# A change to a kernel

A Trainium2 kernel in raw Bass. Each change is traced through the code before it is run; then its result is given, and at the end why.

## The inputs

From the reference program:

~~~python
D_MODEL = 1024
BATCH = 1
SEQ = 256
DEPTH = 2
GRID_W = 64
CTX_LEN = 256
HEAD_DIM = 64
N_Q_HEADS = 8
N_KV_HEADS = 2
Q_PER_KV = N_Q_HEADS // N_KV_HEADS
ATTN_WIDTH = N_Q_HEADS * HEAD_DIM
KV_WIDTH = N_KV_HEADS * HEAD_DIM
N_FOURIER_GROUPS = 8
FOURIER_GROUP_DIM = 64
FOURIER_WIDTH = N_FOURIER_GROUPS * FOURIER_GROUP_DIM
MIX_WIDTH = ATTN_WIDTH + FOURIER_WIDTH
IN_WIDTH = ATTN_WIDTH + 2 * KV_WIDTH + FOURIER_WIDTH
WINDOW = 128
BLOCK = 128
FFN_HIDDEN = -(-8 * D_MODEL // (3 * 256)) * 256
ROPE_THETA = 10000.0
ROPE_PAIRS_PER_AXIS = HEAD_DIM // 4
RMS_EPS = 1e-6
N_MOD = 6
NEG_INF = -1e30
CHUNK = 64
D_RWKV = D_MODEL // 2
RWKV_HEAD = 64
RWKV_HEADS = D_RWKV // RWKV_HEAD
LORA_W = 64
LORA_A = 64
LORA_V = 32
LORA_G = 160
RWKV_GN_EPS = 64e-5
D_MLSTM = D_MODEL // 2
MLSTM_HEADS = 4
MLSTM_HEAD = D_MLSTM // MLSTM_HEADS
CONV_W = 4
MLSTM_NORM_EPS = 1e-5
D_FF = ((8 * D_MODEL // 3 + 255) // 256) * 256
NORM_EPS = 1e-6
HALF = 0.5
N_GATE = 2 * D_MODEL
def setup_inputs(seed=0):
    out = dict(first_inputs(seed))
    for name, value in second_inputs(seed + 1).items():
        if name != "x":
            out[name + "_2"] = value
    return out
def setup_inputs(seed=0):
    import zlib
    import numpy as np
    out = dict(_drawn_inputs(seed))
    spreads = {}
    factors = {'sink': 8.0,
     'rw_w_up_2': 4.106,
     'rw_a0_2': 3.311,
     'rw_k_k_2': 4.796,
     'rw_k_a_2': 2.863,
     'rw_gn_w_2': 3.502,
     'rw_gn_b_2': 7.171,
     'vres_bias_2': 62.32,
     'ml_conv_b_2': 8.0,
     'ml_i_bias_2': 64.0,
     'ml_norm_w_2': 3.248,
     'vres_down_2': 8.0,
     'vres_up_2': 8.0,
     'ffn2_norm_2': 3.263}
    for name, (base, spread) in spreads.items():
        noise = np.random.default_rng([zlib.crc32(name.encode()), seed]).standard_normal(out[name].shape)
        drawn = base * np.exp(spread * noise) if base else spread * noise
        out[name] = __import__('jax').numpy.asarray(drawn.astype(out[name].dtype))
    for name, factor in factors.items():
        out[name] = (out[name] * factor).astype(out[name].dtype)
    return out
~~~

## The kernel

This version passes the check below. Parts that the changes do not touch are left out, as marked.

~~~python
from contextlib import ExitStack
import numpy as np
import concourse.bass as bass
from concourse import mybir
F32 = mybir.dt.float32
F32R = mybir.dt.float32r
ALU = mybir.AluOpType
ACT = mybir.ActivationFunctionType
AX_X = mybir.AxisListType.X
P = 128
D = 1024
T = 256
KD = D // P
# ... lines 14 to 18 left out
QT = 4
CHUNK = 64
NC_ = T // CHUNK
UNITS = QT * NC_
# ... lines 23 to 44 left out
    at, out = 0, {}
# ... lines 46 to 67 left out
def constants():
# ... lines 69 to 116 left out
    side = lambda part, where: np.concatenate([part[n] for n in where], 1).astype(np.float32)
    return side(c1, C1), side(c2, C2)
class Steps:
    def __init__(self, names):
        self.place = {n: i + 1 for i, n in enumerate(names)}
        self.count = len(names)
    def at(self, name, rnd):
        return rnd * self.count + self.place[name]
def program(nc, wa, wd, c1_in, c2_in, vec_in, small_in, four_in, x_in, ctx_in, out):
    with ExitStack() as ctx:
# ... lines 127 to 130 left out
        ring_a = sb("ring_a", 2, 2, KD, P)
# ... lines 132 to 155 left out
        ps = ctx.enter_context(nc.psum_tensor("ps", [P, 8, 512], F32))
# ... lines 157 to 226 left out
        ya, yb = gg, bhc
        inv_norm = tmp[0:8, 3, :]
        umix = work[:, 6 * QT * T:8 * QT * T].rearrange("p (a b) -> p a b", b=T)
        a_loaded = [sem("a_loaded0"), sem("a_loaded1")]
        d_loaded = [sem("d_loaded0"), sem("d_loaded1")]
        a_used, d_used = sem("a_used"), sem("d_used")
# ... lines 233 to 252 left out
        rw_v, rw_a, rw_p, vres_v, vres_a, vres_p, lev_v, lev_a, lev_p, lev_g, ch_v, ch_a, ch_p = (
            sem(n) for n in ("rw_v", "rw_a", "rw_p", "vres_v", "vres_a", "vres_p", "lev_v", "lev_a", "lev_p", "lev_g",
                             "ch_v", "ch_a", "ch_p"))
        ml_v, ml_a, ml_p = (sem(n) for n in ("ml_v", "ml_a", "ml_p"))
# ... lines 257 to 260 left out
        br_ready, br_part, br_free = (sem(n) for n in ("br_ready", "br_part", "br_free"))
        RV = Steps(["diff", "mix", "kk", "kq", "lw", "scan", "ka", "kp", "rkr", "rnmax", "rn", "l0", "kkn", "b", "bon",
                    "kt", "bh", "kh", "rt", "khc", "bhc", "at", "x1", "xt1", "x", "xt", "mrt", "mt", "art",
                    "s1", "ym", "yc", "yq", "s2", "yr", "yn", "gn", "gb", "ya"])
# ... lines 265 to 271 left out
        CV = Steps(["dec", "nu", "s"])
        MVS = Steps(["c0", "c1", "c2", "c3", "mn", "lf", "F", "g", "M", "fm", "nm", "hc"]
                    + [f"{n}{j}" for j in range(QT) for n in ("rec", "hs", "yb")])
# ... lines 275 to 286 left out
        split_id = {key: i for i, key in enumerate(k for k in order if k[0] in ("pre_ffn", "ffn1", "mix", "ffn2"))}
        n_two, onto_id = {}, {}
        for i, key in enumerate(order):
# ... lines 290 to 312 left out
        for l in range(LAYERS):
            base = A_B2[l] + FT
            stages += [(f"ffn{3 + 2 * l}", A_B2[l], FT, 3 + 2 * l),
                       (f"proj2{l}", base, PROJ2, None), (f"br{l}", base + PROJ2, BR2, None),
                       (f"out2{l}", base + PROJ2 + BR2, OUT2, None),
                       (f"ffn{4 + 2 * l}", base + PROJ2 + BR2 + OUT2, FT, 4 + 2 * l)]
        chunk0, n = {}, 0
        for name, _, count, _ in stages:
            chunk0[name] = n
# ... lines 322 to 330 left out
        def ada_chunk(g):
            name = [m for m, _ in ada_parts if ada_from[m] <= g][-1]
            return chunk0[f"ada{name}"] + g - ada_from[name]
# ... lines 334 to 338 left out
        def wait(eng, semaphore, value, i=None, step=2):
# ... lines 340 to 343 left out
        def gates_at(what, i):
# ... lines 345 to 348 left out
            return [GATES + 2 * len(LEVELS) + (i if what == "chunk" else NC_ + i)]
# ... lines 350 to 353 left out
        def shift_of(l, part, which):
            return lambda k: mod[:, l * NMOD + part * KD + k, which:which + 1]
# ... lines 356 to 361 left out
        def _(sp):
            def load_a(c, slot, src, wait=True):
                if wait:
                    sp.wait_ge(a_used, c - 1)
                sp.dma_start(ring_a[:, slot].rearrange("p a b c -> p (a b c)"), src).then_inc(a_loaded[slot], 16)
# ... lines 367 to 370 left out
            for name, first, count, call in stages:
                c0 = chunk0[name]
# ... lines 373 to 409 left out
        def _(pool):
# ... lines 411 to 421 left out
            for l in range(LAYERS):
# ... lines 423 to 425 left out
                def rest_t(t, i=None):
                    n, c = l * NT2 + t, chunk0[f"proj2{l}"] + t // 2
                    wait(pool, t_hi_ready, n + 1, i, 4)
                    for part in range(2):
                        k = slice(part * KD // 2, (part + 1) * KD // 2)
                        done = t_half if part == 0 else a_used if last_of_chunk(t) else t_even
                        nc.gpsimd.tensor_tensor(t_lo[:, t % 2, k], ring_a[:, c % 2, t % 2, k],
# ... lines 433 to 445 left out
        def _(act):
# ... lines 447 to 476 left out
            def round_a(call, f, i=None):
                c, t = chunk0[f"ffn{call}"] + f, call * FT + f
# ... lines 479 to 481 left out
                for part in range(2):
                    nc.scalar.copy(w_hi[:, f % 2, part], ring_a[:, c % 2, part]).then_inc(hi_a, 1)
# ... lines 484 to 518 left out
            def tile_ready(stage, i):
                if i % 2:
                    act.wait_ge(a_used, chunk0[stage] + i // 2 + 1)
# ... lines 522 to 571 left out
            def ada(g):
# ... lines 573 to 575 left out
                else:
                    act.wait_ge(a_used, ada_chunk(g) + 1)
# ... lines 578 to 632 left out
            for l in range(LAYERS):
# ... lines 634 to 637 left out
                c0 = chunk0[f"proj2{l}"]
                def round_t(t, i=None):
# ... lines 640 to 643 left out
                    nc.scalar.copy(t_hi[:, t % 2], ring_a[:, c % 2, t % 2]).then_inc(t_hi_ready, 1)
# ... lines 645 to 649 left out
                else:
                    act.wait_ge(br_free, KD * l)
# ... lines 652 to 735 left out
                act.wait_ge(ml_v, MVS.at("c3", l))
# ... lines 737 to 749 left out
                act.wait_ge(ml_v, MVS.at("hc", l))
# ... lines 751 to 753 left out
                nc.scalar.activation(yb, ps[:, 2:4, :].rearrange("p a (b t) -> p (a b) t", t=T), ACT.Sqrt,
# ... lines 755 to 765 left out
                for c in range(NC_):
                    step = l * NC_ + c
# ... lines 768 to 782 left out
                act.wait_ge(br_free, (l + 1) * KD)
# ... lines 784 to 788 left out
        def _(dve):
# ... lines 790 to 804 left out
            def gains(done, chunks, which):
                dve.wait_ge(ada_free, chunks)
                parts = [(1, "pre_mix", 1.0), (2, "post_mix", 0.0), (4, "pre_ffn", 1.0), (5, "post_ffn", 0.0)]
                for l, i in which:
                    part, name, plus = parts[i]
                    v0, v1 = V[f"{name}{l}"]
                    ins = nc.vector.scalar_tensor_tensor(
                        gain[:, l, i], mod[:, l * NMOD + part * KD:l * NMOD + (part + 1) * KD, :], plus,
# ... lines 813 to 846 left out
            def rest_a(call, f, i=None):
                c, t = chunk0[f"ffn{call}"] + f, call * FT + f
                for part in range(2):
                    n = 2 * t + part + 1
                    dve.wait_ge(hi_a, n if i is None else i * 4 + n)
                    ins = nc.vector.tensor_tensor(w_lo[:, f % 2, part], ring_a[:, c % 2, part],
                                                  w_hi[:, f % 2, part].bitcast(F32), ALU.subtract)
                ins.then_inc(a_used, 1)
# ... lines 855 to 938 left out
            for l in range(LAYERS):
# ... lines 940 to 969 left out
                for which in ([0, 1] if l == 0 else [0]):
# ... lines 971 to 976 left out
                    dve.wait_ge(a_used, chunk0[f"ffn{2 * l + which}"])
# ... lines 978 to 998 left out
            for l in range(LAYERS):
# ... lines 1000 to 1078 left out
                for tap in range(4):
                    if tap:
                        dve.wait_ge(ml_v, MVS.at(f"c{tap - 1}", l))
# ... lines 1082 to 1089 left out
                    ins.then_inc(ml_v, 1)
                def m(name):
                    dve.wait_ge(ml_v, MVS.at(name, l))
                dve.wait_ge(ml_p, MP.at("if", l))
                dve.wait_ge(ml_a, MA.at("ln", l))
                nc.vector.tensor_scalar(row_f, ps[0:4, 6, T:2 * T], vcol(f"fb{l}", 0)[0:4], 0.0, ALU.add, ALU.min)\
                    .then_inc(ml_v, 1)
                m("mn")
                nc.vector.tensor_tensor(row_g, row_f, row_m, ALU.subtract).then_inc(ml_v, 1)
                m("lf")
                ones_row = const("one")[0:4].to_broadcast([4, T])
                nc.vector.tensor_tensor_scan(row_f, ones_row, row_g, 0.0, ALU.mult, ALU.add).then_inc(ml_v, 1)
                m("F")
                nc.vector.scalar_tensor_tensor(row_g, ps[0:4, 6, 0:T], vcol(f"ib{l}", 0)[0:4], row_f,
                                               ALU.add, ALU.subtract).then_inc(ml_v, 1)
                m("g")
                nc.vector.tensor_tensor_scan(row_m, ones_row, row_g, 0.0, ALU.mult, ALU.max).then_inc(ml_v, 1)
                m("M")
                nc.vector.tensor_tensor(row_f, row_f, row_m, ALU.add).then_inc(ml_v, 1)
                m("fm")
                nc.vector.tensor_scalar(row_m, row_m, -1.0, None, ALU.mult).then_inc(ml_v, 1)
                def masked(dst, bank, mask):
                    return nc.vector.tensor_tensor(
                        dst.rearrange("p j (c t) -> p j c t", t=CHUNK),
                        ps[:, bank:bank + 2, :].rearrange("p b (j c t) -> p (b j) c t", c=NC_, t=CHUNK),
                        const(mask)[:, None, None, :].to_broadcast([P, QT, NC_, CHUNK]), ALU.mult)
# ... lines 1116 to 1166 left out
                nc.vector.scalar_tensor_tensor(hc, wide(0), -1.0 / P, hN, ALU.mult, ALU.add).then_inc(ml_v, 1)
                next_level(0)
                def standardise(j):
                    nc.vector.reciprocal(yb[:, j, :], yb[:, j, :]).then_inc(ml_v, 1)
                    m(f"rec{j}")
                    nc.vector.tensor_tensor(hc[:, j, :], hc[:, j, :], yb[:, j, :], ALU.mult).then_inc(ml_v, 1)
                    m(f"hs{j}")
                    nc.vector.scalar_tensor_tensor(yb[:, j, :], hc[:, j, :], vcol(f"ml_w{l}", j),
                                                   z[:, MO + j, 1:T + 1], ALU.mult, ALU.mult).then_inc(ml_v, 1)
# ... lines 1176 to 1193 left out
                for c in range(NC_):
                    step = l * NC_ + c
                    if c == 0:
                        nc.vector.memset(state[:, 0], 0.0).then_inc(ch_v, 1)
                    else:
                        dve.wait_ge(ch_v, CV.at("s", step - 1))
                        nc.vector.tensor_tensor(
                            sdec, state[:, c % 2],
                            e1[:, :, c * CHUNK + CHUNK - 1:c * CHUNK + CHUNK].to_broadcast([P, QT, HD]),
                            ALU.mult).then_inc(ch_v, 1)
                    dve.wait_ge(ch_p, CP.at("u", step))
                    nc.vector.tensor_scalar(nu[:, :, c * CHUNK:(c + 1) * CHUNK],
                                            ps[:, 1, 0:QT * HD].rearrange("p (j v) -> p j v", v=HD), -1.0, None,
                                            ALU.mult).then_inc(ch_v, 1)
                    dve.wait_ge(ch_p, CP.at("s", step))
                    sp_ = ps[:, 4, 0:QT * HD].rearrange("p (j v) -> p j v", v=HD)
                    if c:
                        dve.wait_ge(ch_v, CV.at("nu", step))
                        nc.vector.tensor_tensor(state[:, (c + 1) % 2], sp_, sdec, ALU.add).then_inc(ch_v, 1)
                    else:
                        nc.vector.tensor_copy(state[:, 1], sp_).then_inc(ch_v, 1)
# ... lines 1215 to 1217 left out
                dve.wait_ge(ch_p, CP.at("y", l * NC_ + NC_ - 1))
# ... lines 1219 to 1239 left out
                nc.vector.tensor_tensor(ya, tmp, gg, ALU.mult).then_inc(rw_v, 1)
                dve.wait_ge(t_free, (l + 1) * NT2)
                for n in range(KD):
                    r = l * KD + n
                    if n % 2:
                        dve.wait_ge(a_used, chunk0[f"br{l}"] + n // 2 + 1)
                    else:
                        dve.wait_ge(br_ready, r // 2 + 1)
# ... lines 1248 to 1252 left out
                    nc.vector.tensor_tensor(umix[:, n, :], umix[:, n, :], xs[:, n % 2, :], ALU.add).then_inc(br_free, 1)
                for n in range(KD // 2):
                    dve.wait_ge(a_used, chunk0[f"out2{l}"] + n + 1)
# ... lines 1256 to 1266 left out
        def _(pe):
            ones, ident = const("ones"), const("ident")
            def chunk_here(c, slot, i=None):
                n = 16 * (c // 2 + 1)
                pe.wait_ge(a_loaded[slot], n if i is None else i * 16 + n)
            pe.wait_ge(cs_ready, 1)
            def ada(g, halfway=None):
# ... lines 1274 to 1277 left out
                else:
                    c = ada_chunk(g)
                    chunk_here(c, c % 2)
                    tiles, done = ring_a[:, c % 2], a_used
# ... lines 1282 to 1314 left out
            def ffn(call, key):
                c0, d0 = chunk0[f"ffn{call}"], call * FT
                def gate_up(f, i=None):
                    c, t = c0 + f, d0 + f
                    wait(pe, a_used, c + 1, i)
                    if f >= 2 or call:
                        wait(pe, hid_mul, t - 1, i)
                    for k in range(KD):
                        if f == 0:
                            split_here(key, k)
                        for part in range(2):
                            mm = split_product(ps[:, 4 + f % 2, part * T:part * T + T],
                                               (w_hi[:, f % 2, part, k, :], w_lo[:, f % 2, part, k, :],
                                                h_hi[:, k, :], h_lo[:, k, :]),
                                               start=(k == 0 and part == 0), stop=(k == KD - 1))
# ... lines 1330 to 1348 left out
            def tile_done(mm, stage, i):
                mm.then_inc(a_used if i % 2 else proj_ready, 1)
            def project(stage, i, h, cols):
                p, slot = tile0[stage] + i, (chunk0[stage] + i // 2) % 2
                if i % 2 == 0:
                    chunk_here(chunk0[stage] + i // 2, slot)
                if p >= 2:
                    pe.wait_ge(proj_free, p - 1)
                for k in range(KD):
                    mm = nc.tensor.matmul(ps[:, 4 + p % 2, 0:cols.stop - cols.start], ring_a[:, slot, i % 2, k, :],
                                          h[:, k, cols], start=(k == 0), stop=(k == KD - 1))
                tile_done(mm, stage, i)
            def project_tokens(stage, i, h, blocks):
                p, slot = tile0[stage] + i, (chunk0[stage] + i // 2) % 2
                if i % 2 == 0:
                    chunk_here(chunk0[stage] + i // 2, slot)
                if p >= 2:
                    pe.wait_ge(proj_free, p - 1)
                for b in range(blocks):
                    for k in range(KD):
                        mm = nc.tensor.matmul(ps[:, 4 + p % 2, b * P:(b + 1) * P], h[:, k, b * P:(b + 1) * P],
                                              ring_a[:, slot, i % 2, k, :], start=(k == 0), stop=(k == KD - 1))
# ... lines 1371 to 1499 left out
            for l in range(LAYERS):
# ... lines 1501 to 1503 left out
                p0, c0 = l * NT2, chunk0[f"proj2{l}"]
                def tile_here(t, part, i=None):
                    if part == 0:
                        wait(pe, t_half, p0 + t + 1, i, 4)
                    elif last_of_chunk(t):
                        wait(pe, a_used, c0 + t // 2 + 1, i, 2)
# ... lines 1510 to 1522 left out
                def value_tiles(t):
                    pe.wait_ge(t_free, p0 + t)
                    for u in range(2):
                        for part in range(2):
                            tile_here(t + u, part)
                    for b in range(2):
                        for k in range(KD):
                            cols = slice(b * P, (b + 1) * P)
                            out = ps[:, 5 if t == MV else 7, b * T:(b + 1) * T].rearrange("p (a n) -> p a n", n=P)
                            for i, (act_, w) in enumerate(((h_hi, t_hi), (h_lo, t_hi), (h_hi, t_lo))):
# ... lines 1533 to 1607 left out
                def unit(v, u, h):
                    j, c = u // NC_, u % NC_
# ... lines 1610 to 1623 left out
                pe.wait_ge(ml_v, MVS.at("g", l))
# ... lines 1625 to 1628 left out
                pe.wait_ge(ml_v, MVS.at("nm", l))
# ... lines 1630 to 1643 left out
                                              start=False, stop=True)
                    mm.then_inc(mh_arg, 1)
                    if h >= 2:
                        pe.wait_ge(mh_pm, r - 1)
                    for b in range(2):
                        c = slice(0, T) if b == 0 else slice(T, T + P)
                        mm = nc.tensor.matmul(ps[:, 2 + o, c], nsq[:, QT + h, b * P:(b + 1) * P], nsq[:, h, b * P:T],
                                              start=True, stop=True)
                    mm.then_inc(mh_s, 1)
                    if h >= 2:
                        pe.wait_ge(mh_ems, r - 1)
                    nc.tensor.matmul(ps[:, 4 + o, 0:T], pick.to_broadcast([4, P]), f_m, start=True, stop=True)\
                        .then_inc(mh_em, 1)
                front(0)
                for h in range(4):
                    r, o = l * 4 + h, h % 2
                    if h < 3:
                        front(h + 1)
                    pe.wait_ge(mh_pm, r + 1)
                    if h >= 2:
                        pe.wait_ge(mh_h, r - 1)
                    for c0_, left in ((0, lambda b: mv[:, b, h * P:(h + 1) * P]), (T, lambda b: ones)):
                        nc.tensor.matmul(ps[:, 6 + o, c0_:c0_ + T], left(0), pm[:, o, 0:T], start=True, stop=False)
                        mm = nc.tensor.matmul(ps[:, 6 + o, c0_ + P:c0_ + T], left(1), pm[:, o, T:T + P],
                                              start=False, stop=True)
                    mm.then_inc(mh_nd, 1)
                pe.wait_ge(mh_ems, l * 4 + 4)
                tile(gates_at("mean", 0)[0])
                pe.wait_ge(mh_h, l * 4 + 4)
                for j in range(QT):
                    mm = nc.tensor.matmul(ps[:, j // 2, half(j)], ones, hN[:, j, :], start=True, stop=True)
                mm.then_inc(ml_p, 1)
                tile(gates_at("mean", 1)[0])
                pe.wait_ge(ml_a, MA.at("hq", l))
                for j in range(QT):
                    mm = nc.tensor.matmul(ps[:, 2 + j // 2, half(j)], ones, hN[:, j, :], start=True, stop=True)
                mm.then_inc(ml_p, 1)
                pe.wait_ge(ml_a, MA.at("hsd", l))
                for i in range(len(LEVELS)):
                    step = l * len(LEVELS) + i
                    pe.wait_ge(lev_g, step + 1)
                    for b in range(2):
                        if i:
                            pe.wait_ge(lev_v, LV.at(f"x{b}", step - 1))
                        per_unit(0, aoff, xs, range(b * 8, b * 8 + 8)).then_inc(lev_p, 1)
                    for t in gates_at("level", i)[:1]:
                        tile(t, bank=6)
                    for b in range(2):
                        us = range(b * 8, b * 8 + 8)
                        pe.wait_ge(lev_a, LA.at(f"w{b}", step))
                        if i < len(LEVELS) - 1:
                            per_unit(2, xt, ws, us)
                        per_unit(4, ws, xt, us).then_inc(lev_p, 1)
                    for t in gates_at("level", i)[1:]:
                        tile(t, bank=6)
                pe.wait_ge(lev_v, LV.at("x1", l * len(LEVELS) + len(LEVELS) - 1))
                pe.wait_ge(rw_a, RA.at("bhct", l))
                for c in range(NC_):
                    step = l * NC_ + c
                    def sums(out, pairs):
                        for j in range(QT):
                            for h in range(2):
                                rows = slice(h * HD, h * HD + HD)
                                for i, (left, right) in enumerate(pairs):
                                    mm = nc.tensor.matmul(out(j, rows), left(j, rows), right(j, rows), start=(i == 0),
                                                          stop=(i == len(pairs) - 1))
                        return mm
                    def here(v):
                        return lambda j, rows: v[rows, j, c * CHUNK:(c + 1) * CHUNK]
                    old = lambda j, rows: state[rows, c % 2, j, :]
                    narrow = lambda bank: lambda j, rows: ps[rows, bank, j * HD:(j + 1) * HD]
                    if c:
                        pe.wait_ge(ch_v, CV.at("s", step - 1))
                    carried = [(here(kt), old)] if c else []
                    sums(narrow(0), [(here(mt), here(v_t))] + carried).then_inc(ch_p, 1)
                    tile(gates_at("chunk", c)[0], bank=6)
                    pe.wait_ge(ch_a, step + 1)
                    sums(narrow(1), [(here(xt), here(rr))]).then_inc(ch_p, 1)
                    pe.wait_ge(ch_v, CV.at("nu", step))
                    sums(narrow(4), [(here(khc_t), here(v_t)), (here(bhc_t), here(nu))]).then_inc(ch_p, 1)
# ... lines 1724 to 1730 stand in the diff
                    mm = nc.tensor.transpose(ps[0:64, u // 4, u % 4 * P:(u % 4 + 1) * P],
                                             yy[:, j, c * CHUNK:(c + 1) * CHUNK], ident)
# ... lines 1733 to 1757 stand in the diff
                norm(("ffn2", l, 0))
                ffn(4 + 2 * l, ("ffn2", l, 0))
            norm(("final", 0, 0))
def tiles_of(w):
    k, n = w.shape
    return w.reshape(k // P, P, n // P, P).transpose(2, 1, 0, 3)
def chunks_of(tiles):
    if len(tiles) % 2:
        tiles = np.concatenate([tiles, np.zeros_like(tiles[:1])])
    n, p, k, c = tiles.shape
    return tiles.reshape(n // 2, 2, p, k, c).transpose(0, 2, 1, 3, 4).reshape(n // 2, p, -1)
def columns(v):
    return np.asarray(v).reshape(-1, P).T
def lay_out(a):
    zeros = lambda *s: np.zeros(s, np.float32)
    ffn_chunks = lambda g, u: np.stack([tiles_of(g), tiles_of(u)], 1).reshape(-1, P, KD, P)
    wa = [chunks_of(tiles_of(a["w_ada"][l])) for l in range(LAYERS)]
    q_heads = [h for j in range(4) for h in (j, j + 4)]
    q_cols = np.concatenate([np.arange(h * HD, h * HD + HD) for h in q_heads])
    for l in range(LAYERS):
        w = a["w_in"][l]
        w = np.concatenate([w[:, 512:640], w[:, q_cols], w[:, 640:768], w[:, 768:1280]], 1)
        w_out = np.concatenate([a["w_out"][l][q_cols], a["w_out"][l][512:]], 0)
        wa += [chunks_of(tiles_of(w)), chunks_of(tiles_of(w_out)),
               chunks_of(ffn_chunks(a["w_gate"][l], a["w_up"][l]))]
    small, mus = [], []
    for l in range(LAYERS):
        w = a["w_in_2"][l]
        at = 0
        part = {}
        for name, n in (("r", 512), ("k", 512), ("v", 512), ("xw", 64), ("xa", 64), ("xg", 160), ("mq", 512),
                        ("mk", 512), ("mv", 512), ("mo", 512), ("mi", 4), ("mf", 4), ("g", 2048)):
            part[name] = w[:, at:at + n]
            at += n
        down = a["vres_down_2"][l - 1] if l else zeros(D, 32)
        misc = np.concatenate([part["xg"][:, P:], part["mi"], zeros(D, 28), part["mf"], zeros(D, 28), down], 1)
        w = np.concatenate([part["r"], part["k"], part["v"], part["xw"], part["xa"], part["xg"][:, :P], misc,
                            part["mq"], part["mk"], part["mo"], part["mv"], part["g"]], 1)
        br = np.concatenate([tiles_of(a["br_a_2"][l]), tiles_of(a["br_b_2"][l])], 2)
        f1, f2 = a["ffn1_w_in_2"][l], a["ffn2_w_in_2"][l]
        wa += [chunks_of(ffn_chunks(f1[:, :FFN], f1[:, FFN:])), chunks_of(tiles_of(w)), chunks_of(br),
               chunks_of(tiles_of(a["w_out_2"][l])), chunks_of(ffn_chunks(f2[:, :FFN], f2[:, FFN:]))]
        up = a["vres_up_2"][l - 1] if l else zeros(32, 512)
        g_up = a["rw_g_up_2"][l]
        small.append(np.concatenate([np.concatenate([a["rw_w_up_2"][l], a["rw_a_up_2"][l]], 0), g_up[:P],
                                     np.concatenate([g_up[P:], zeros(64, 512), up], 0)], 1))
        mu = a["shift_mu_2"][l]
        mus.append(np.concatenate([mu, zeros(96)]))
    wd = np.concatenate([a["w_down"], np.stack([a[f"ffn{i}_w_out_2"][l] for l in range(LAYERS) for i in (1, 2)])])
    wd = wd.reshape(-1, P, D)
    vec = {"c": np.stack([a["c"][0].reshape(KD, P), a["c_ctx"].reshape(KD, P)], 1).reshape(-1, P).T,
           "b_ada": columns(a["b_ada"].reshape(-1)), "final": columns(a["final_norm_2"]),
           "vbias1": columns(a["vres_bias_2"][0]),
           "sink": np.broadcast_to(a["sink"].reshape(1, -1), (P, LAYERS * 8))}
    for l in range(LAYERS):
        for name, src in (("pre_mix", "norm_pre_mix"), ("post_mix", "norm_post_mix"), ("pre_ffn", "norm_pre_ffn"),
                          ("post_ffn", "norm_post_ffn"), ("ffn1", "ffn1_norm_2"), ("mix", "mix_norm_2"),
                          ("ffn2", "ffn2_norm_2"), ("conv_b", "ml_conv_b_2"), ("w0", "rw_w0_2"), ("a0", "rw_a0_2"),
                          ("k_k", "rw_k_k_2"), ("k_a", "rw_k_a_2"), ("r_k", "rw_r_k_2"), ("gn_w", "rw_gn_w_2"),
                          ("gn_b", "rw_gn_b_2"), ("ml_w", "ml_norm_w_2")):
            vec[f"{name}{l}"] = columns(a[src][l].reshape(-1))
        for t in range(4):
            vec[f"tap{t}{l}"] = columns(a["ml_conv_w_2"][l, t])
        vec[f"mu{l}"] = columns(mus[l])
        for name, src in (("ib", "ml_i_bias_2"), ("fb", "ml_f_bias_2")):
            vec[f"{name}{l}"] = np.concatenate([a[src][l], zeros(P - 4)])[:, None]
    vec = np.concatenate([vec[n] for n in V], 1)
    four = np.zeros((LAYERS, QT, 2, HD, 2, HD), np.float32)
    w4 = a["w_fourier"].reshape(LAYERS, QT, 2, HD, HD)
    for h in range(2):
        four[:, :, h, :, h, :] = w4[:, :, h]
    four = four.reshape(LAYERS * QT, P, P).transpose(1, 0, 2).reshape(P, -1)
    c1, c2 = constants()
    rows = lambda v: np.asarray(v[0]).T.reshape(KD, P, T).transpose(1, 0, 2)
    full = np.ascontiguousarray
    return {"wa": full(np.concatenate(wa)), "wd": full(wd), "c1": full(c1), "c2": full(c2), "vec": full(vec),
            "small": full(np.stack(small)), "four": full(four), "x": full(rows(a["x"])), "ctx": full(rows(a["ctx"]))}
def kernel(**inputs):
    import concourse.bacc as bacc
    from concourse.bass_utils import run_bass_kernel_spmd
# ... lines 1838 to 1844 left out
~~~

## The check

Each version is built for the chip and then run in the instruction-level simulator with its race detector on. The run must end, and the outputs must be finite and agree with the reference within bounds. A version can fail by a data race, a semaphore race, a deadlock, NaN or inf, wrong values, a read of memory that it has not written, or a refusal by the build. The simulator fills memory that was never written with NaN and refuses most reads of bytes that still belong to an earlier tile.

## Change 1, to the kernel above

~~~diff
--- before.py
+++ after.py
@@ -1724,7 +1724,18 @@
                     carried = [(here(rt), old)] if c else []
                     sums(lambda j, rows: ps[rows, 2 + j // 2, j % 2 * T + c * CHUNK:j % 2 * T + (c + 1) * CHUNK],
                          carried + [(here(mrt), here(v_t)), (here(art), here(nu))]).then_inc(ch_p, 1)
+                def branch(n, part):
+                    c, y = chunk0[f"br{l}"] + n // 2, (ya, yb)[part]
+                    for k in range(QT):
+                        mm = nc.tensor.matmul(ps[:, 4 + n % 2, part * T:(part + 1) * T],
+                                              ring_a[:, c % 2, n % 2, part * QT + k, :], y[:, k, :],
+                                              start=(k == 0), stop=(k == QT - 1))
+                    return mm
                 tile(gates_at("y", 0)[0], bank=6)
+                pe.wait_ge(ml_v, MVS.at(f"yb{QT - 1}", l))
+                chunk_here(chunk0[f"br{l}"], chunk0[f"br{l}"] % 2)
+                branch(0, 1)
+                branch(1, 1)
                 pe.wait_ge(rw_v, RV.at("yn", l))
                 for u in range(UNITS):
                     j, c = u // NC_, u % NC_
@@ -1733,25 +1744,21 @@
                 mm.then_inc(rw_p, 1)
                 tile(gates_at("y", 1)[0], bank=6)
                 pe.wait_ge(rw_v, RV.at("ya", l))
-                pe.wait_ge(ml_v, MVS.at(f"yb{QT - 1}", l))
                 for n in range(KD):
                     c = chunk0[f"br{l}"] + n // 2
-                    if n % 2 == 0:
-                        chunk_here(c, c % 2)
                     if n >= 2:
+                        if n % 2 == 0:
+                            chunk_here(c, c % 2)
                         pe.wait_ge(br_free, l * KD + n - 1)
-                    for part, y in enumerate((ya, yb)):
-                        for k in range(QT):
-                            mm = nc.tensor.matmul(ps[:, 4 + n % 2, part * T:(part + 1) * T],
-                                                  ring_a[:, c % 2, n % 2, part * QT + k, :], y[:, k, :],
-                                                  start=(k == 0), stop=(k == QT - 1))
-                    mm.then_inc(a_used if n % 2 else br_ready, 1)
-                pe.wait_ge(br_free, (l + 1) * KD)
+                        branch(n, 1)
+                    branch(n, 0).then_inc(a_used if n % 2 else br_ready, 1)
                 for n in range(KD // 2):
                     c = chunk0[f"out2{l}"] + n
                     chunk_here(c, c % 2)
                     for i in range(2):
                         for k in range(KD):
+                            if n == 0 and i == 0:
+                                pe.wait_ge(br_free, l * KD + k + 1)
                             mm = nc.tensor.matmul(ps[:, n, i * T:(i + 1) * T], ring_a[:, c % 2, i, k, :], umix[:, k, :],
                                                   start=(k == 0), stop=(k == KD - 1))
                     mm.then_inc(a_used, 1)
~~~

### Trace

1. The diff, in order.
 - New helper `branch(n, part)`: matmuls into `ps[:, 4 + n % 2, part * T:(part + 1) * T]` from `ring_a[:, c % 2, n % 2, part * QT + k, :]` and `ya` or `yb`, with no increment of its own.
 - After gate tile y0: a wait on `ml_v` at `yb3`, `chunk_here` for the first `br` chunk, then `branch(0, 1)` and `branch(1, 1)`. These write banks 4 and 5, columns 256..511, before the wait on `rw_v` at "yn".
 - Removed: the `ml_v` wait before the branch loop, and `chunk_here` for n = 0.
 - Branch loop: for n >= 2, part 1 then part 0; for n = 0 and 1, part 0 only. The increment sits on part 0.
 - Removed: `pe.wait_ge(br_free, (l + 1) * KD)` before `out2`. Added: a wait per k for n = 0, i = 0.

2. Operands. With T = 256 and QT = 4, part 1 reads ring rows 4..7 of the tile half n % 2, as the old loop did for `yb`. The output is 256 fp32 columns inside one 2 KiB bank. The arithmetic per (n, part) is unchanged.

3. Is `yb` written before the early read? `yb` is finished by `standardise(j)`, whose third increment of `ml_v` is the step `yb{j}`. `MVS` ends with `rec3, hs3, yb3`, so `MVS.at("yb3", l)` is the last value of the layer and covers all four j. `yb` is the buffer `bhc`; the chunk loop is preceded by `pe.wait_ge(rw_a, RA.at("bhct", l))`, and the early branches only read it. The wait travelled with the read, so this closes.

4. Can the earlier `chunk_here` block for ever? `load_a` for chunk c waits `a_used >= c - 1`, so the first `br` chunk B needs chunk B-2 consumed. From `lay_out`, the projection has 12 + 3 + 16 + 16 = 47 tiles, padded to 48, so 24 chunks. Gates begin at tile 31; if the y indices are 14 and 15, as the printed return suggests, y0 is tile 45 and y1 is tile 46. Tile 45 closes chunk 22 of 24, which is B-2, and y0 comes before the new wait. The pool's `rest_t` increments `a_used` for it without the tensor queue needing to reach y1. No cycle appears in the printed lines.

5. Do `a_used` and `br_ready` keep their counts? The early branches carry no increment. For n = 0 the part 0 call gives `br_ready`, for n = 1 it gives `a_used`, and so on to n = 7. The order against the pool's increment for tile 46 is unchanged, since y1 still precedes the loop. When `branch(0, 0)` completes, `branch(0, 1)` has completed too: the Trainium skill's TensorE page has matmuls completing in program order. Counts hold.

6. Does `start=True` on part 0 damage part 1? By the Trainium skill's PSUM page the flag clears written-bits over the bank, not data. Part 1's group is already stopped when part 0 starts, so its sums stay. The transposes between them go to `u // 4`, banks 0..3, and gate y1 to bank 6. Nothing printed overwrites banks 4 and 5 in the interval.

7. The per-k `out2` wait. For n = 0, i = 0, k = 0 it needs `br_free >= 8l + 1`, for k = 3 it needs 8l + 4, and for k = 7 it needs 8l + 8. `umix[:, n, :]` gets its final add with `.then_inc(br_free, 1)`, so value 8l + k + 1 covers `umix[:, k]`. All later i and n follow k = 7 on the same queue. The destinations are banks 0..3, while the vector engine is working on branch results in 4 and 5. The wait on "ya" stands before them and follows the read-out of the transposes. This holds.

8. Bank reuse in the loop: n = 2 waits `br_free >= 8l + 1`, so result 0 is out of bank 4; n = 7 waits 8l + 6. Both parts come after the wait. Holds.

9. What released banks 4 and 5 for the early branches? Bank 5 was last used by the level products `per_unit(4, ws, xt, us)`; the wait on `lev_v` at "x1" of the last level precedes the chunk loop. Bank 5 is free.

10. Bank 4 is used again in the chunk loop: `sums(narrow(4), ...).then_inc(ch_p, 1)` writes `ps[rows, 4, 0:256]`. The vector engine waits `CP.at("s", step)`, then reads `sp_ = ps[:, 4, 0:QT * HD]`, for c = 3 through `tensor_tensor(state[:, 0], sp_, sdec, ALU.add)`, and increments `ch_v` to "s". For c = 1..3 the tensor queue waits on "s" of step - 1, so steps 0..2 are covered. After c = 3 no such wait follows.

11. Which line, then, orders the c = 3 read of bank 4 before `branch(0, 1)`? In the old code it was `pe.wait_ge(rw_v, RV.at("yn", l))`: the vector engine produces "yn" after its `dve.wait_ge(ch_p, CP.at("y", ...))`, later in its FIFO than the "s" step. The new branches stand before that wait. What remains in front is the y sums, gate y0, the `a_loaded` wait and `ml_v` at `yb3`. The first and third depend on the tensor, pool, scalar and DMA queues, with no printed dependence on "s" of step 3. The inside of `tile` is left out.

12. Could `yb3` carry the order? `standardise` is defined before the chunk loop on the vector engine, right after `hc` and `next_level(0)`; its calls are left out. Its input is the scalar engine's Sqrt, which the tensor queue already awaits as `hsd` before the levels, so nothing printed pushes the calls past the chunk loop. Lines 1215 to 1217 could hold one, but no printed line shows it. With the calls among the levels, `yb3` is met before chunk 0 and orders nothing here.

13. The columns are disjoint, 0..255 against 256..511, so no byte is shared. Disjoint columns do not help: the Trainium skill's PSUM page says a tensor write and a vector access to one bank and quadrant collide even at disjoint columns. `branch(0, 1)` writes all 128 partitions, hence all four quadrants, of bank 4 while the last state read may still be running.

14. Weighing. The counts, the load order, the written-bits and the `umix` waits hold. The exposed place is `branch(0, 1)` in bank 4 against the c = 3 state read, which lost its ordering when the matmul moved above the "yn" wait. It arises already at l = 0. The forecast is a race on that PSUM bank; the doubt is an unseen `standardise` call after the last "s".

Verdict before the run: it fails with a data race (chance of passing: 27 in 100).

### Result

The version failed with a data race.

~~~text
PsumBankConflict: PSUM bank conflict (core 0): PE WRITE(ps) and the earlier DVE READ(ps) both use PSUM bank 4, partitions 0-31, and nothing orders them: the earlier instruction is DVE instruction #1212 and engine PE is only synchronized with DVE instructions through #1211.
Prior Instruction I-5273 : DVE TensorTensor wait:S[ch_v]>=11 out=[dt.float32@work_set+25883:[[27000, 128], [1, 256]]] in=[dt.float32@ps_set+2048:[[4096, 128], [1, 256]], dt.float32@work_set+26395:[[27000, 128], [1, 256]]] op=AluOpType.add  update:S[ch_v]++1
Current Instruction I-11531 :  PE Matmult wait:S[a_loaded0]>=1392 out=[dt.float32@ps_set+2304:[[4096, 128], [1, 256]]] in=[dt.float32@work_set+1024:[[27000, 128], [1, 256]], dt.float32@ring_a_set+512:[[4096, 128], [1, 128]]] start_tensor_calc=True stop_tensor_calc=False tile_size=(128, 128) tile_position=(0, 0) 
~~~

## Trying a fix

Steps 10 to 13 found this fault. The DVE read of bank 4 after `ch_v` >= 11 is the c = 3, l = 0 state add; "nu" gives PE only that 11. `branch(0, 1)` must wait for its "s", count 12.

~~~diff
--- before.py
+++ after.py
@@ -1735,4 +1735,5 @@
                 pe.wait_ge(ml_v, MVS.at(f"yb{QT - 1}", l))
                 chunk_here(chunk0[f"br{l}"], chunk0[f"br{l}"] % 2)
+                pe.wait_ge(ch_v, CV.at("s", l * NC_ + NC_ - 1))
                 branch(0, 1)
                 branch(1, 1)
~~~

The new wait asks `ch_v` for 12 at l = 0 and 24 at l = 1, so the last bank 4 read is complete before `branch(0, 1)`. The read needs only products already issued on the tensor queue, so no cycle arises. No increment is added and no count moves. `branch(1, 1)` in bank 5 follows "x1". The remaining doubt is a fault hidden behind the first, likeliest at the earlier `out2` start, whose neighbours are partly left out. Chance of passing: 88 in 100.

The patched version passed the check.

The pass confirms that the wait for the last "s" cures the fault and that nothing else fails the check; the patched version was not run on a chip. It gives up only the overlap of the two early branches with that state add; both still precede the wait on "yn". The forecast's "needs only products already issued on the tensor queue" is too narrow: the add also waits for `CV.at("nu", step)` and reads `sdec`, both from the vector queue.

## Why change 1 failed

The deciding rule is in the message and in the Trainium skill's PSUM page: a tensor write and a vector access to one bank and quadrant need an order between them even at disjoint columns. Formerly the "yn" wait gave it, since "yn" comes later on the vector queue than the read; the line that issues "yn" is left out, and its place is taken from the order of `RV` and the vector wait on `CP.at("y", ...)` after the chunk loop. By that page a chip would be harmed too if they overlap in time, with a collision error and mostly wrong data in the read. No chip run is shown.

The trace in hindsight. The forecast of the trace was right, and steps 10 to 13 decided it. The doubt in step 12, a `standardise` call after the last "s", is settled: the wait on `yb3` stood before the failing matmul, yet PE was synchronized only through #1211, so `yb3` did not cover the read.

Step 4's gate indices and step 9's `per_unit` rest on left-out lines. The message shows no more of the former than that the chunk wait was reached, and the pass of the patched version agrees with both. Step 11 leaves the vector queue out of what the y sums depend on: they read `nu`, and the wait for it gives PE a count of 11, one short of the last "s".

To carry over. When matmuls are hoisted above a wait, list every read and write by another engine that this wait had ordered in the PSUM bank and quadrants they write, whatever the columns; a wait on the step before the last such access, here "nu" rather than "s", does not cover it.
